# A change to a kernel

A Trainium2 kernel in raw Bass for eight cores. Each change is traced through the code before it is run; then its result is given, and at the end why.

## The inputs

From the reference program:

~~~python
D_MODEL = 1024
BATCH = 8
SEQ = 2048
DEPTH = 2
DEC_BATCH = 128
DEC_SEQ = 1
PAST_LEN = 16384
D_MIX = D_MODEL
D_A = 3 * D_MIX // 8
D_C = 3 * D_MIX // 8
D_B = D_MIX - D_A - D_C
POOL_WINDOWS = (2, 4, 8, 16)
N_POOL_GROUPS = len(POOL_WINDOWS)
POOL_GROUP_DIM = D_B // N_POOL_GROUPS
POOL_STATE = max(POOL_WINDOWS) - 1
CONV_A_WIDTH = 31
CONV_C_WIDTH = 3
D_IN = 2 * D_A + D_B + 3 * D_C
D_FF = 4 * D_MODEL
D_PLE = 256
EPS = 1e-6
def setup_inputs(seed: int = 0) -> dict:
    key = jax.random.key(seed)
    ks = jax.random.split(key, 32)
    f32 = jnp.float32
    nrm = lambda k, shape, s: jax.random.normal(k, shape, f32) * s
    return {
        "x_prompt": nrm(ks[0], (BATCH, SEQ, D_MODEL), 1.0),
        "x_sample": nrm(ks[1], (DEC_BATCH, DEC_SEQ, D_MODEL), 1.0),
        "state_conv_a": nrm(ks[2], (DEPTH, DEC_BATCH, CONV_A_WIDTH - 1, D_A), 1.0),
        "state_pool": nrm(ks[3], (DEPTH, DEC_BATCH, POOL_STATE, D_B), 1.0),
        "state_conv_c": nrm(ks[4], (DEPTH, DEC_BATCH, CONV_C_WIDTH - 1, D_C), 1.0),
        "p_prompt": nrm(ks[5], (DEPTH, BATCH, SEQ, D_PLE), 1.0),
        "p_sample": nrm(ks[6], (DEPTH, DEC_BATCH, DEC_SEQ, D_PLE), 1.0),
        "norm_mix_g": 1.0 + nrm(ks[7], (DEPTH, D_MODEL), 0.05),
        "w_in": nrm(ks[8], (DEPTH, D_MODEL, D_IN), D_MODEL ** -0.5),
        "conv_a_w": nrm(ks[9], (DEPTH, CONV_A_WIDTH, D_A), CONV_A_WIDTH ** -0.5),
        "conv_a_b": nrm(ks[10], (DEPTH, D_A), 0.02),
        "ln_a_g": 1.0 + nrm(ks[11], (DEPTH, D_A), 0.05),
        "ln_a_b": nrm(ks[12], (DEPTH, D_A), 0.02),
        "pool_w": nrm(ks[13], (DEPTH, N_POOL_GROUPS, POOL_GROUP_DIM, POOL_GROUP_DIM), POOL_GROUP_DIM ** -0.5),
        "pool_scale": 1.0 + nrm(ks[14], (DEPTH, D_B), 0.1),
        "conv_c_w": nrm(ks[15], (DEPTH, CONV_C_WIDTH, D_C), CONV_C_WIDTH ** -0.5),
        "w_out": nrm(ks[16], (DEPTH, D_MIX, D_MODEL), D_MIX ** -0.5),
        "norm_mlp_g": 1.0 + nrm(ks[17], (DEPTH, D_MODEL), 0.05),
        "w_up": nrm(ks[18], (DEPTH, D_MODEL, D_FF), D_MODEL ** -0.5),
        "w_down": nrm(ks[19], (DEPTH, D_FF, D_MODEL), D_FF ** -0.5),
        "norm_ple_g": 1.0 + nrm(ks[20], (DEPTH, D_MODEL), 0.05),
        "w_ple_gate": nrm(ks[21], (DEPTH, D_MODEL, D_MODEL), D_MODEL ** -0.5),
        "w_ple_proj": nrm(ks[22], (DEPTH, D_PLE, D_MODEL), D_PLE ** -0.5),
        "final_norm_g": 1.0 + nrm(ks[23], (D_MODEL,), 0.05),
    }
~~~

## The kernel

This version passes the check below. Parts that the changes do not touch are left out, as marked.

~~~python
import numpy as np
from contextlib import ExitStack
import concourse.bass as bass
import concourse.mybir as mybir
from concourse.bass_utils import run_bass_kernel_spmd
F32 = mybir.dt.float32
BF16 = mybir.dt.bfloat16
ALU = mybir.AluOpType
AF = mybir.ActivationFunctionType
AX = mybir.AxisListType
NCORES = 8
D = 1024
# ... lines 13 to 15 left out
SEGW = 1040
# ... lines 17 to 20 left out
DEPTH = 2
# ... lines 22 to 25 left out
NQ, NDM = 24, 5
# ... lines 27 to 31 left out
    def __init__(self, idx, seg, li, s0, ph, ns=0):
        self.idx, self.li, self.s0, self.ph, self.ns = idx, li, s0, ph, ns
        self.lo, self.wp = s0 * 128, ph * 128
        self.w, self.h0 = self.wp + ns, seg * 1024 + s0 * 128
SEG_TILES = [
# ... lines 37 to 39 left out
PASSES = [(l, seg) for l in range(DEPTH) for seg in range(2)]
LAST = len(PASSES) - 1
def phase_order(ph, n, tiles, s_tail=0, r_head=0):
# ... lines 43 to 50 left out
def pass_steps(n):
    l, seg = PASSES[n]
    tiles = SEG_TILES[seg]
    main = phase_order("out", 8, tiles, r_head=OUT_HEAD)
    main += phase_order("up", 32, tiles, r_head=UP_HEAD)
    for ph, m, t in phase_order("down", 8, tiles, s_tail=1):
# ... lines 57 to 62 left out
    after = [[] for _ in range(len(main) + 1)]
# ... lines 64 to 72 left out
    for i, (ph, m, t) in enumerate(main):
        if ph in norm_of and (ph != "ple" or n == LAST):
# ... lines 75 to 86 left out
            if done and kind == "ple" and n == LAST:
                for c in range(8):
                    at = main.index(("ple", c // 2, tiles[t.li - 1])) if t.li else place
# ... lines 90 to 120 left out
def later_steps(n):
    tiles, past = SEG_TILES[PASSES[n][1]], SEG_TILES[PASSES[n - 1][1]]
    out = [("u", "", 0, t) for t in tiles] + TAIL[n - 1] + [("u", "", 1, t) for t in tiles]
    rows = [("np", "ple", c, t) for t in past for c in range(8)]
# ... lines 125 to 131 left out
class Marks:
# ... lines 133 to 139 left out
    def inc(self, name, *key, by=1):
        self.now[name] = self.now.get(name, 0) + by
        self.made[(name,) + key] = self.now[name]
        return self.sem(name), by
    def dma(self, name, *key):
        return self.inc(name, *key, by=16)
# ... lines 146 to 150 left out
    def wait_ge(self, name, *key):
        v = self.marks.value((name,) + key)
        if self.past.get(name, 0) < v:
            self.eng.wait_ge(self.marks.sem(name), v)
            self.past[name] = v
# ... lines 156 to 165 left out
class Builder:
# ... lines 167 to 170 left out
    def dram_in(self, name, shape):
        return self.nc.dram_tensor(name, list(shape), F32, kind="ExternalInput").ap()
    def dram_out(self, name, shape):
        return self.nc.dram_tensor(name, list(shape), F32, kind="ExternalOutput").ap()
    def sb(self, name, shape, dt):
        return self.es.enter_context(self.nc.sbuf_tensor(name, list(shape), dt))
    def declare(self):
        di, do = self.dram_in, self.dram_out
        self.xt = di("xt", [128, 8, TP])
        self.pt = di("pt", [DEPTH, 128, 2, TP])
        self.prm = di("prm", [128, NPARAM])
# ... lines 182 to 188 stand in the diff
            "w_in": di("w_in", [DEPTH, 17, 128, 1024]), "w_out": di("w_out", [DEPTH, 8, 128, 1024]),
            "w_up": di("w_up", [DEPTH, 32, 128, 1024]), "w_down": di("w_down", [DEPTH, 32, 128, 1024]),
            "w_pg": di("w_pg", [DEPTH, 8, 128, 1024]), "w_pp": di("w_pp", [DEPTH, 4, 128, 512]),
# ... lines 192 to 202 left out
    def alloc(self):
        nc, sb = self.nc, self.sb
        self.M = Marks(nc, self.es, self.counted)
        self.H = sb("H", [128, 8, TP], F32)
        self.N = sb("N", [128, 8, SEGW], BF16)
        self.R = sb("R", [128, 32 * SEGW], BF16)
        self.HID = self.R[:, :].rearrange("p (c t) -> p c t", c=32)
        at = {"R": 0}
        def carve(home, shape, dt, lo=None):
            n = 1
            for s in shape:
                n *= s
            if lo is None:
                lo = at[home]
                at[home] = (lo + n * (4 if dt == F32 else 2) + 31) // 32 * 32
                assert at[home] <= 32 * SEGW * 2, (home, at[home])
            hi = lo + n * (4 if dt == F32 else 2)
            v = self.R[:, lo // 2:hi // 2]
            if dt == F32:
                v = v.bitcast(F32)
            if len(shape) == 2:
                v = v.rearrange("p (a b) -> p a b", a=shape[0])
# ... lines 225 to 234 stand in the diff
        self.XQ = [carve("R", [512], BF16, lo=sums + i * 1024) for i in range(12)]
        self.YM = carve("R", [NQ, 128], BF16, lo=at["R"])
        self.YSQ = carve("R", [NQ, 128], BF16)
        self.GQ = carve("R", [NQ, 4 + 128], BF16, lo=at["R"])
        self.V = carve("R", [10, 128], F32)
        self.T = carve("R", [8, 128], F32)
        self.SIG = [carve("R", [512], F32) for _ in range(2)]
        self.STA = carve("R", [3, 48], F32)
        self.STU = carve("R", [2, 32], F32)
        self.STV = carve("R", [3, 18], F32)
        self.SCC = carve("R", [3, NS_TOK, 2], F32)
# ... lines 246 to 259 left out
        self.PRM = sb("PRM", [128, NPARAM], F32)
# ... lines 261 to 265 left out
        self.BKF = sb("BKF", [128, 128], F32)
        self.BKB = sb("BKB", [128, 128], BF16)
        self.PW = sb("PW", [128, DEPTH, 2, 128], BF16)
        self.INVW = sb("INVW", [128, 2], F32)
        self.INVC = sb("INVC", [128, 2, 8, 2], F32)
        self.FIX = sb("FIX", [128, 8, 2], F32)
        self.RS = sb("RS", [128, SEGW], F32)
        self.ACC = self.RS[:, 0:512].rearrange("p (q m) -> p q m", q=4)
# ... lines 274 to 277 left out
        self.YAS = small[:, 0:48].rearrange("p (a b) -> p a b", a=3)
        self.TAS = small[:, 48:96].rearrange("p (a b) -> p a b", a=3)
# ... lines 280 to 286 stand in the diff
        self.bank_of = {}
        self.worder, self.wdone = [], {}
# ... lines 289 to 299 left out
        for n, (l, seg) in enumerate(PASSES):
# ... lines 301 to 322 left out
    def mix_order(self, n):
        seg = PASSES[n][1]
        tiles = SEG_TILES[seg]
        def gates(*ms):
# ... lines 327 to 333 stand in the diff
            out += ([("ln_s", 0, None)] if seg else []) + [("silu", 0, None)]
# ... lines 335 to 344 stand in the diff
        return self.UTW[n == 0][0:2]
    def window_rows(self, n):
        return self.UTW[n == 0][2:4]
    def col(self, at):
        return self.PRM[:, at:at + 1]
    def gain(self, kind, n, c):
        l = PASSES[n][0]
# ... lines 352 to 362 left out
    def pe_program(self):
        nc, M = self.nc, self.M
# ... lines 365 to 385 left out
        def project(key, freed_by, i, rhs, cols, order=range(8), k0=0):
            pb = bank(key, freed_by)
# ... lines 388 to 405 left out
        def sums(kind, n, c, t):
            at = self.sum_count.get((kind, n, t.idx), 0)
# ... lines 408 to 416 left out
            pb = self.PB[self.bank_of[("ss", kind, n, t.idx)]]
# ... lines 418 to 427 left out
            nc.tensor.matmul(pb[:, 0:t.w], self.ONB[:], q[:, 0:t.w],
                             start=(at == 0), stop=(at == 7 or added)).then_inc(*M.inc("sum", kind, n, c, t.idx))
# ... lines 430 to 435 left out
        def fresh_rows(t):
            def rows(k):
# ... lines 438 to 440 left out
        def a_step(n, what, kind, m, t):
# ... lines 442 to 445 left out
            elif what == "a":
                sg, sv = weight("w_in", n, 3 + m), weight("w_in", n, m)
                ag = ("ag", n, m, t.idx), ("sg", n, m, t.idx), sg
                av = ("av", n, m, t.idx), ("glu", n, m, t.idx), sv
# ... lines 450 to 461 left out
            elif what == "gate":
                gate(n - 1, m, t, False)
# ... lines 464 to 469 stand in the diff
                for dm in range(NDM):
                    ins = nc.tensor.matmul(pb[:, a * 128:(a + 1) * 128], self.DG[:, q, dm, :], self.GQ[:, q, 4 - dm:132 - dm],
                                           start=(dm == 0), stop=(dm == NDM - 1))
            ins.then_inc(*M.inc("mm", "conv", n, g))
        def ln_sums(n, g):
            if g == 0:
# ... lines 476 to 486 stand in the diff
                ins = nc.tensor.matmul(self.PB[self.bank_of[("ln_q", n)]][:, 0:128], self.BKB[:], self.YSQ[:, q, :],
                                       start=(q == 0), stop=(q == NQ - 1))
            if g == 5:
                ins.then_inc(*M.inc("mm", "ln_q", n))
        def ln_sums_samples(n):
            pb = bank(("ln_ss", n), ("xm_s", n))
# ... lines 493 to 496 left out
            pb = bank(("ln_qs", n), ("var_s", n))
# ... lines 498 to 501 left out
        def pool_map(n, tiles):
            for i in range(2):
                for t in tiles:
                    pb = bank(("pool", n, i, t.idx), ("mix_b", n, i, t.idx))
# ... lines 506 to 512 stand in the diff
                for t in SEG_TILES[PASSES[n][1]]:
                    gate(n, m, t, False)
        def mixing(n, seg):
            tiles = SEG_TILES[seg]
            def cc(j, t):
# ... lines 518 to 528 stand in the diff
            for j in range(3):
                for t in tiles:
                    if n > 0 or j > 0:
                        cc(j, t)
# ... lines 533 to 548 left out
        def out_rows(n, t):
            def rows(k):
                if k < 3:
                    pe.wait_ge("mix_a%d" % k, n)
                    if t.ns:
                        pe.wait_ge("mix_as", n, k)
                elif k < 5:
# ... lines 556 to 562 stand in the diff
            def groups(tile):
                return [(("out", n, c, tile.idx), ("h", "out", n, c, tile.idx), weight("w_out", n, c)) for c in range(OUT_HEAD)]
            if m >= OUT_HEAD:
# ... lines 566 to 573 left out
        def up(n, m, t):
            def rows(k):
# ... lines 576 to 583 left out
        def down(n, what, m, t):
# ... lines 585 to 588 left out
            pb = self.PB[self.bank_of[key]]
# ... lines 590 to 596 left out
        def gate(n, m, t, ahead):
            def rows(k):
                pe.wait_ge("n", "ple", n, k, t.idx)
                return self.NP[:, k, t.lo:t.lo + t.w]
            def proj(c):
                pe.wait_ge("pt_in", n)
                if n == LAST:
                    pe.wait_ge("last_pp")
                    pb = bank(("pp", n, c, t.idx), ("gated", n, c, t.idx))
# ... lines 606 to 644 left out
        for n, (l, seg) in enumerate(PASSES):
# ... lines 646 to 653 left out
    def act_program(self):
        nc, M = self.nc, self.M
        act = Side(M, nc.scalar)
        def psum(*key):
            act.wait_ge("mm", *key)
            return self.PB[self.bank_of[key]]
# ... lines 660 to 671 left out
        def inverse(kind, n, t):
            r = self.root(kind, n, t)
            act.wait_ge("sum", kind, n, self.sum_end[(kind, n, t.idx)], t.idx)
            pb = self.PB[self.bank_of[("ss", kind, n, t.idx)]]
# ... lines 676 to 684 left out
        def u_copy(n, i, t):
            pb = psum("u", n, i, t.idx)
# ... lines 687 to 706 left out
        def silu(n, l, j):
# ... lines 708 to 715 left out
            nc.scalar.activation(self.T[:], self.YQ[:, j * 8:j * 8 + 8, :], AF.Tanh).then_inc(*M.inc("th", n, j))
        def silu_samples(n, l):
            act.wait_ge("xn_s", n)
            for j in range(3):
# ... lines 720 to 723 left out
                nc.scalar.activation(self.TAS[:, j, :], ya, AF.Tanh).then_inc(*M.inc("th_s", n, j))
# ... lines 725 to 728 left out
        def mixing(n, l, seg):
            for what, j, t in self.mix_order(n):
# ... lines 731 to 734 left out
                elif what == "c":
                    cc = ring(self.SIG, self.sig_of, ("cc", n, j, t.idx))
                    nc.scalar.copy(cc[:, 0:t.w], psum("cc", n, j, t.idx)[:, 0:t.w]).then_inc(*M.inc("cc", n, j, t.idx))
# ... lines 738 to 744 left out
                    silu(n, l, j)
                elif what == "silu_s":
                    silu_samples(n, l)
# ... lines 748 to 754 stand in the diff
                square(kind, n, m, t)
            elif what == "norm":
# ... lines 757 to 761 left out
            elif what == "up":
# ... lines 763 to 765 left out
                pb = self.PB[self.bank_of[("up", n, m, t.idx)]]
                nc.scalar.activation(self.HID[:, m, t.lo:t.lo + t.w], pb[:, 0:t.w], AF.Square).then_inc(*M.inc("hid", n, m, t.idx))
            elif what in ("ple", "gate"):
                ple_tanh(n if what == "ple" else n - 1, m, t)
# ... lines 770 to 778 stand in the diff
            for what, kind, m, t in A_STEPS[n]:
                if what == "sq":
# ... lines 781 to 787 left out
                elif what == "a":
                    pb = psum("ag", n, m, t.idx)
                    s = ring(self.SIG, self.sig_of, ("glu", n, m, t.idx))
                    nc.scalar.activation(s[:, 0:t.w], pb[:, 0:t.w], AF.Tanh, scale=0.5).then_inc(*M.inc("sg", n, m, t.idx))
# ... lines 792 to 800 left out
    def dve_program(self):
        nc, M = self.nc, self.M
        dve = Side(M, nc.vector)
        def psum(*key):
            dve.wait_ge("mm", *key)
            return self.PB[self.bank_of[key]]
        count = [0]
        def chained(ins):
            count[0] += 1
            ins.then_inc(*M.inc("own", count[0]))
            dve.wait_ge("own", count[0])
# ... lines 812 to 815 left out
        def normed(kind, n, c, t):
# ... lines 817 to 819 left out
            scaled(kind, n, c, t, buf[:, c, t.lo:t.lo + t.w]).then_inc(*M.inc("n", kind, n, c, t.idx))
        def final(kind, n, c, t):
            scaled(kind, n, c, t, self.H[:, c, t.h0:t.h0 + t.w]).then_inc(*M.inc("fo", kind, n, c, t.idx))
        def build_diag(l, j, half=None):
            q, nq = (j * 8, 8) if half is None else (j * 8 + 4 * half, 4)
            ins = nc.vector.tensor_tensor(self.DG[:, q:q + nq, :, :].rearrange("p q d (r c) -> p (q d r) c", c=16),
                                          self.MSK[:].unsqueeze(1).broadcast_to([128, nq * 40, 16]),
                                          self.WT[:, q * 40:(q + nq) * 40].unsqueeze(2).broadcast_to([128, nq * 40, 16]), op=ALU.mult)
            if half != 0:
# ... lines 829 to 837 stand in the diff
            dve.wait_ge("sg", n, j, t.idx)
            av = psum("av", n, j, t.idx)
            if PASSES[n][1] == 1:
                nc.vector.scalar_tensor_tensor(
                    self.STA[:, j, t.s0 * 4:(t.s0 + t.ph) * 4].rearrange("p (s m) -> p s m", s=t.ph),
                    s[:, 0:t.wp].rearrange("p (s m) -> p s m", s=t.ph)[:, :, 124:128], 1.0,
                    av[:, 0:t.wp].rearrange("p (s m) -> p s m", s=t.ph)[:, :, 124:128], op0=ALU.add, op1=ALU.mult)
# ... lines 845 to 853 stand in the diff
            chained(nc.vector.scalar_tensor_tensor(self.YAS[:, j, :], self.STA[:, j, 32:48], self.CAWT[:, j, 30:31],
                                                   self.YAH[:, j, :], op0=ALU.mult, op1=ALU.add))
            nc.vector.tensor_scalar(self.YAS[:, j, :], self.YAS[:, j, :], self.col(P_CAB + l * 3 + j), None, op0=ALU.add
# ... lines 857 to 860 left out
        def histories(n, part):
            dve.wait_ge("hist_in", n, part)
            for j in (0, 1) if part == 0 else (2,):
                rows = self.HIST[:, j % 2, :, :]
# ... lines 865 to 874 left out
        def conv_out(n, l, g):
            nc.vector.tensor_tensor(self.YQ[:, g * 4:g * 4 + 4, :], psum("conv", n, g)[:].rearrange("p (q m) -> p q m", q=4),
                                    self.PRM[:, P_QB + l * 24 + g * 4:P_QB + l * 24 + g * 4 + 4].unsqueeze(2).broadcast_to([128, 4, 128]),
                                    op=ALU.add).then_inc(*M.inc("yq", n, g))
# ... lines 879 to 882 left out
        def centred(n, j):
            y = self.YQ[:, j * 8:j * 8 + 8, :]
            mean = psum("ln_s", n)[:, 0:128]
            nc.vector.tensor_tensor(y, y, mean.unsqueeze(1).broadcast_to([128, 8, 128]), op=ALU.subtract).then_inc(*M.inc("xm", n, j))
        def normalised(n, j):
# ... lines 888 to 890 left out
            nc.vector.tensor_tensor(y, y, self.RSTD.unsqueeze(1).broadcast_to([128, 8, 128]), op=ALU.mult).then_inc(*M.inc("xn", n, j))
        def gated_a(n, j):
            dve.wait_ge("th", n, j)
            nc.vector.scalar_tensor_tensor(self.YM[:, j * 8:j * 8 + 8, :], self.T[:], 1.0, self.YQ[:, j * 8:j * 8 + 8, :],
                                           op0=ALU.add, op1=ALU.mult).then_inc(*M.inc("ym", n, j))
        def samples_centred(n):
            dve.wait_ge("m2_s", n)
            mean = psum("ln_ss", n)[:, 0:16]
            nc.vector.scalar_tensor_tensor(self.LNS[:, 1, :], psum("ln_qs", n)[:, 0:16], float(D) / DA, self.LNS[:, 0, :],
                                           op0=ALU.mult, op1=ALU.subtract).then_inc(*M.inc("var_s", n))
            nc.vector.tensor_tensor(self.YAS[:], self.YAS[:], mean.unsqueeze(1).broadcast_to([128, 3, 16]), op=ALU.subtract
                                    ).then_inc(*M.inc("xm_s", n))
        def samples_norm(n):
            dve.wait_ge("xm_s", n)
            dve.wait_ge("rstd_s", n)
            nc.vector.tensor_tensor(self.YAS[:], self.YAS[:], self.LNS[:, 1, :].unsqueeze(1).broadcast_to([128, 3, 16]), op=ALU.mult
                                    ).then_inc(*M.inc("xn_s", n))
# ... lines 908 to 927 stand in the diff
                chained(ins)
                chained(nc.vector.tensor_tensor(self.FIX[:], sums[:, :, 2:4], self.INVC[:, i, :, :], op=ALU.mult))
                ins = nc.vector.tensor_tensor(out[:, :, 0:2], self.FIX[:], u[:, :, 2:4], op=ALU.subtract)
            ins.then_inc(*M.inc("pld", n, i))
        def gated_x(n, j, t):
            cc = self.SIG[self.sig_of[("cc", n, j, t.idx)][0]]
            dve.wait_ge("cc", n, j, t.idx)
            cx = psum("cx", n, j, t.idx)
            if t.ns:
                nc.vector.tensor_tensor(self.STV[:, j, 2:18], cx[:, t.wp:t.w], cc[:, t.wp:t.w], op=ALU.mult)
# ... lines 938 to 943 stand in the diff
                nc.vector.memset(self.V[:, 0:2, 0:1], 0.0)
                nc.vector.tensor_copy(self.VC[:, j, :], self.V[:, 8:10, 127])
            else:
                nc.vector.tensor_copy(self.V[:, 0:2, 0:1], self.VC[:, j, :].unsqueeze(2))
                nc.vector.tensor_copy(self.STV[:, j, 0:2], self.V[:, 8:10, 127]).then_inc(*M.inc("stv", n, j))
            chained(nc.vector.tensor_copy(self.V[:, 0:2, 1:128], self.V[:, 8:10, 0:127]))
            acc = self.RS[:, 0:1024].rearrange("p (s m) -> p s m", s=8)
            chained(nc.vector.tensor_scalar(acc, self.V[:, 2:10, :], w2, None, op0=ALU.mult))
            chained(nc.vector.scalar_tensor_tensor(acc, self.V[:, 1:9, :], w1, acc, op0=ALU.mult, op1=ALU.add))
            ins = nc.vector.scalar_tensor_tensor(acc, self.V[:, 0:8, :], w0, acc, op0=ALU.mult, op1=ALU.add)
            if seg == 1:
                v0, v1, v2 = self.SCC[:, j, :, 0], self.SCC[:, j, :, 1], self.STV[:, j, 2:18]
                a = self.RS[:, 1024:1040]
                chained(nc.vector.tensor_scalar(a, v2, w2, None, op0=ALU.mult))
# ... lines 958 to 966 stand in the diff
            g = self.SIG[self.sig_of[("ple", n, m, t.idx)][0]][:, 0:t.w]
            h = self.H[:, m, t.h0:t.h0 + t.w]
# ... lines 969 to 972 left out
            nc.vector.scalar_tensor_tensor(h, g, 0.5, h, op0=ALU.mult, op1=ALU.add).then_inc(*M.inc("h", "ple", n, m, t.idx))
        def gates(n, *ms):
            for m in ms if n >= 0 else []:
                for t in SEG_TILES[PASSES[n][1]]:
# ... lines 977 to 986 stand in the diff
                if n > 0 and g < len(SEG_TILES[1 - seg]):
                    gated_ple(n - 1, 1, SEG_TILES[1 - seg][g])
                if seg == 1 and g == 4:
                    states(n, l, 2)
                if n == 0 and g == 3:
# ... lines 992 to 1017 stand in the diff
            gated_a(n, 2)
            if seg == 1:
                samples_gated(n)
# ... lines 1021 to 1024 left out
        def step(n, what, kind, m, t):
# ... lines 1026 to 1035 left out
            elif what == "out":
                h = self.H[:, m, t.h0:t.h0 + t.w]
                nc.vector.tensor_tensor(h, h, psum("out", n, m, t.idx)[:, 0:t.w], op=ALU.add).then_inc(*M.inc("h", "out", n, m, t.idx))
            elif what == "up":
                pb = psum("up", n, m, t.idx)[:, 0:t.w]
                nc.vector.tensor_scalar(pb, pb, 0.0, None, op0=ALU.max).then_inc(*M.inc("relu", n, m, t.idx))
            elif what == "hi":
                r = self.root("mlp", n, t)
                pb = psum("down", n, m, t.idx)[:, 0:t.w]
# ... lines 1045 to 1047 left out
                nc.vector.tensor_tensor(h, h, pb, op=ALU.add).then_inc(*M.inc("h", "down", n, m, t.idx))
# ... lines 1049 to 1072 left out
        for n, (l, seg) in enumerate(PASSES):
# ... lines 1074 to 1105 left out
    def pool_program(self):
        nc, M = self.nc, self.M
        pool = Side(M, nc.gpsimd)
        count = [0]
        def load(i):
            name, n, at = self.worder[i]
# ... lines 1112 to 1117 left out
        def load_p(n):
# ... lines 1119 to 1124 left out
            lo, wide = seg * 1024, SEGW if seg else 1024
            nc.gpsimd.dma_start(out=self.PT[:, :, 0:wide], in_=self.pt[l][:, :, lo:lo + wide]).then_inc(*M.dma("pt_in", n))
        def chained(ins):
            count[0] += 1
            ins.then_inc(*M.inc("pool_own", count[0]))
            pool.wait_ge("pool_own", count[0])
        def windows(n, i):
# ... lines 1132 to 1148 left out
            ins = nc.gpsimd.tensor_tensor(t4[w, 0:2, 1:130], t2[w, 0:2, 1:130], t2[w, 6:8, 0:129], op=ALU.add)
# ... lines 1150 to 1154 left out
            nc.gpsimd.tensor_copy(t4[0:64, :, 2:130], t2[0:64, :, 2:130]).then_inc(*M.inc("tw", n, i))
        def add_conv(n):
            pool.wait_ge("yq", n, 1)
            chained(nc.gpsimd.tensor_tensor(self.ACC, self.YQ[:, 0:4, :], self.YQ[:, 4:8, :], op=ALU.add))
            for g in (2, 3):
                pool.wait_ge("yq", n, g)
                chained(nc.gpsimd.tensor_tensor(self.ACC, self.ACC, self.YQ[:, g * 4:g * 4 + 4, :], op=ALU.add))
            pool.wait_ge("yq", n, 4)
            nc.gpsimd.tensor_tensor(self.ACC, self.ACC, self.YQ[:, 16:20, :], op=ALU.add).then_inc(*M.inc("ln_acc", n))
        def add_squares(kind, n, c, t):
            acc = (self.RS if kind == "mlp" else self.NXS)[:, t.lo:t.lo + t.w]
# ... lines 1166 to 1169 left out
            if kind == "nx" and c == 0 and n > 0:
                pool.wait_ge("mm", "pp", n - 1, 7, SEG_TILES[PASSES[n - 1][1]][-1].idx)
            if c == 0:
                ins = nc.gpsimd.tensor_copy(acc, sq)
            else:
                pool.wait_ge("pooled", kind, n, c - 1, t.idx)
                ins = nc.gpsimd.tensor_tensor(sq if c == 7 else acc, acc, sq, op=ALU.add)
# ... lines 1177 to 1183 left out
                elif what == "sq" and kind in POOLED:
                    added.setdefault(behind, []).append((kind, n, m, t))
        pool.wait_ge("x_in0_t0")
# ... lines 1187 to 1192 stand in the diff
        begin = [self.worder.index(("w_in", n, 6)) for n in range(LAST + 1)]
        for i in range(NSLOT, len(self.worder)):
            name, n, at = self.worder[i]
            if name == "w_down" and at == 24:
                load_p(n)
            if name == "w_down" and at == 8 and n == LAST:
                pool.wait_ge("mm", "up", n, 31, SEG_TILES[PASSES[n][1]][-1].idx)
                for k in range(4):
                    nc.gpsimd.dma_start(out=self.PPL[:, k, :, :], in_=self.wd["w_pp"][PASSES[n][0], k].rearrange("p (k n) -> p k n", k=4)
# ... lines 1202 to 1210 stand in the diff
                if i == self.worder.index(("w_in", conv, 11)) + NSLOT:
                    add_conv(conv)
            load(i)
            for squares in added.get(i, []):
                add_squares(*squares)
        for what, kind, m, t in STEPS[LAST] + TAIL[LAST]:
            if what == "fo" and kind == "fin" and t.li == 0:
                pool.wait_ge("rs", kind, LAST, t.idx)
                h = self.H[:, m, t.h0:t.h0 + t.w]
                chained(nc.gpsimd.tensor_tensor(h, h, self.root(kind, LAST, t), op=ALU.mult))
                nc.gpsimd.tensor_scalar(h, h, self.gain(kind, LAST, m), None, op0=ALU.mult
                                        ).then_inc(*M.inc("fo_pool", kind, LAST, m, t.idx))
    def sp_program(self):
        nc, M = self.nc, self.M
        sp = Side(M, nc.sync)
        def load_x(t):
            for c in range(0, 8, 1 if t.idx else 2):
# ... lines 1228 to 1240 stand in the diff
            sp.wait_ge("ym", n, j)
# ... lines 1242 to 1248 stand in the diff
            nc.sync.dma_start(out=self.npp[l], in_=self.STU[:, :, 0:16]).then_inc(*M.dma("so_out", n, 2))
            nc.sync.dma_start(out=self.npn[l], in_=self.STU[:, :, 16:32]).then_inc(*M.dma("so_out", n, 3))
            sp.wait_ge("stv", n, 2)
            sp.wait_ge("v", n, 2, SEG_TILES[1][-1].idx)
            nc.sync.dma_start(out=self.ncp[l], in_=self.STV[:, :, 0:2]).then_inc(*M.dma("so_out", n, 4))
            nc.sync.dma_start(out=self.ncn[l], in_=self.STV[:, :, 2:18]).then_inc(*M.dma("so_out", n))
        load_x(SEG_TILES[0][0])
        nc.sync.dma_start(out=self.BKF[:], in_=self.blk).then_inc(*M.dma("blk_in"))
        nc.sync.dma_start(out=self.MSK[:], in_=self.msk).then_inc(*M.dma("blk_in"))
        nc.sync.dma_start(out=self.WT, in_=self.wt[0]).then_inc(*M.dma("wt_in", 0))
        load_x(SEG_TILES[0][1])
        for n, (l, seg) in enumerate(PASSES):
            if seg == 1:
                sp.wait_ge("mm", "down", n - 1, 7, SEG_TILES[0][-1].idx)
                nc.sync.dma_start(out=self.SCC[:], in_=self.scct[l]).then_inc(*M.dma("st_in", n))
# ... lines 1264 to 1269 left out
            if seg == 1:
                sp.wait_ge("ya_s", n, 2)
                nc.sync.dma_start(out=self.nap[l], in_=self.STA[:, :, 0:32]).then_inc(*M.dma("so_out", n, 0))
                nc.sync.dma_start(out=self.nan[l], in_=self.STA[:, :, 32:48]).then_inc(*M.dma("so_out", n, 1))
            for j in range(3):
                shuffle_back(n, j)
            if n == 0:
                sp.wait_ge("mm", "cb", 0, 2, SEG_TILES[0][-1].idx)
# ... lines 1278 to 1281 left out
            if n == 1:
                sp.wait_ge("pooled", "nx", 1, 7, norm_tiles(1)[-1].idx)
                nc.sync.dma_start(out=self.WT, in_=self.wt[1]).then_inc(*M.dma("wt_in", 1))
            if seg == 0:
                sp.wait_ge("pooled", "nx", n, 7, norm_tiles(n)[-1].idx)
                if n == 2:
                    sp.wait_ge("ya_s", 1, 2)
                nc.sync.dma_start(out=self.CAWT[:], in_=self.caw[:, l]).then_inc(*M.dma("hist_in", n, "w"))
# ... lines 1290 to 1326 left out
def kernel(x_prompt, x_sample, state_conv_a, state_pool, state_conv_c, p_prompt, p_sample,
# ... lines 1328 to 1347 left out
    prm = np.concatenate([chunks(norm_mix_g, 8), chunks(norm_mlp_g, 8), chunks(norm_ple_g, 8), chunks(f(final_norm_g)[None], 8),
# ... lines 1349 to 1387 left out
    def rows(a):
# ... lines 1389 to 1403 left out
~~~

## The check

Each version is built for the chip and then run in the instruction-level simulator with its race detector on. The run must end, and the outputs must be finite and agree with the reference within bounds. A version can fail by a data race, a semaphore race, a deadlock, NaN or inf, wrong values, a read of memory that it has not written, or a refusal by the build. The simulator fills memory that was never written with NaN and refuses most reads of bytes that still belong to an earlier tile.

## Change 1, to the kernel above

~~~diff
--- before.py
+++ after.py
@@ -182,7 +182,7 @@
         self.caw = di("caw", [128, DEPTH, 3, 31])
         self.wt = di("wt", [DEPTH, 128, NQ * NDM * 8])
         self.blk = di("blk", [128, 128]); self.msk = di("msk", [128, 16])
-        self.gd = self.nc.dram_tensor("gd", [LAST + 1, 3, 128 * 8 * 132], BF16).ap()
+        self.gd = self.nc.dram_tensor("gd", [LAST + 1, 3, 128 * 1024], BF16).ap()
         self.yd = self.nc.dram_tensor("yd", [LAST + 1, 3, 128 * 1024], BF16).ap()
         self.pw = di("pw", [128, DEPTH, 2, 128])
         self.wd = {
@@ -225,10 +225,10 @@
             if len(shape) == 3:
                 v = v.rearrange("p (a b c) -> p a b c", a=shape[0], b=shape[1])
             return v
-        self.GLU = carve("R", [3, 8, 132], BF16)
-        early = at["R"] = self.mix_at(8) * 2
+        self.MIX = carve("R", [8, SEGW], BF16)
         self.NP = carve("R", [8, SEGW], BF16)
         sums = at["R"]
+        early = 8 * SEGW * 2
         self.UTW = {first: [carve("R", [8, 130], F32, lo=(early if first else sums) + i * 4160) for i in range(4)]
                     for first in (True, False)}
         self.YQ = carve("R", [NQ, 128], F32)
@@ -280,7 +280,7 @@
         self.LNS = small[:, 128:160].rearrange("p (a b) -> p a b", a=2)
         self.SMT = small[:, 160:192].rearrange("p (a b) -> p a b", a=2)
         self.YSS = self.SQ[1][:, 384:432].rearrange("p (a b) -> p a b", a=3)
-        self.GC = sb("GC", [128, 3, 8, 4], BF16)
+        self.GC = sb("GC", [128, NQ, 4], BF16)
         self.VC = sb("VC", [128, 3, 2], F32)
         self.UC = sb("UC", [128, 2, 8, 2], F32)
         self.PB = [self.es.enter_context(nc.psum_tensor("pb%d" % i, [128, 512], F32)) for i in range(8)]
@@ -327,7 +327,7 @@
             return [("gate", m, t) for m in ms for t in SEG_TILES[PASSES[n - 1][1]]] if n else []
         out = [("square", g, None) for g in range(6)]
         if n == 0:
-            out[4:4] = [("c", 0, t) for t in tiles]
+            out[0:0] = [("c", 0, t) for t in tiles]
             out += [("ln", 0, None), ("silu", 0, None)]
         else:
             out += [("c", 0, tiles[0]), ("ln", 0, None)] + [("c", 0, t) for t in tiles[1:]]
@@ -335,10 +335,6 @@
         out += [("c", 1, tiles[0]), ("silu", 1, None)] + [("c", 1, t) for t in tiles[1:]] + [("silu", 2, None)]
         out += [("silu_s", 0, None)] if seg else []
         return out + [("c", 2, t) for t in tiles] + [("pool", 0, None)] + gates(2, 3, 4, 5)
-    def mix_at(self, k):
-        return k * SEGW if k < 3 else 3 * 8 * 132 + (k - 3) * SEGW
-    def mix(self, k):
-        return self.R[:, self.mix_at(k):self.mix_at(k) + SEGW]
     def slot(self, i):
         return self.WS[i % NSLOT] if i >= 0 else self.WX[-1 - i]
     def u_rows(self, n):
@@ -464,6 +460,7 @@
         def conv(n, g):
             pb = bank(("conv", n, g), ("yq", n, g))
             pe.wait_ge("diag", PASSES[n][0], g // 2)
+            pe.wait_ge("glu_past", n)
             pe.wait_ge("gq%d" % (g // 2), n)
             for a in range(4):
                 q = g * 4 + a
@@ -476,11 +473,15 @@
                 bank(("ln_s", n), ("xm", n, 2), keep=True)
                 bank(("ln_q", n), ("var", n), keep=True)
             pe.wait_ge("ysq", n, g)
+            if n > 0 and g == 5:
+                pe.wait_ge("ln_acc", n)
+            rows = [self.YQ[:, q, :] for q in range(g * 4, g * 4 + 4)]
+            if n > 0:
+                rows = [self.ACC[:, a, :] for a in range(4)] + rows if g == 5 else []
+            for a, row in enumerate(rows):
+                ins = nc.tensor.matmul(self.PB[self.bank_of[("ln_s", n)]][:, 0:128], self.BKF[:], row,
+                                       start=(a == 0 and (n > 0 or g == 0)), stop=(g == 5 and a == len(rows) - 1))
             if g == 5:
-                pe.wait_ge("ln_acc", n)
-                for a in range(8):
-                    row = self.ACC[:, a, :] if a < 4 else self.YQ[:, 16 + a, :]
-                    ins = nc.tensor.matmul(self.PB[self.bank_of[("ln_s", n)]][:, 0:128], self.BKF[:], row, start=(a == 0), stop=(a == 7))
                 ins.then_inc(*M.inc("mm", "ln_s", n))
             for a in range(4):
                 q = g * 4 + a
@@ -506,7 +507,7 @@
                     pe.wait_ge("pld", n, i)
                     if t.ns:
                         pe.wait_ge("pls", n, i)
-                    nc.tensor.matmul(pb[:, 0:t.w], self.PW[:, PASSES[n][0], i, :], self.mix(3 + i)[:, t.lo:t.lo + t.w],
+                    nc.tensor.matmul(pb[:, 0:t.w], self.PW[:, PASSES[n][0], i, :], self.MIX[:, 3 + i, t.lo:t.lo + t.w],
                                      start=True, stop=True).then_inc(*M.inc("mm", "pool", n, i, t.idx))
         def gates(n, *ms):
             for m in ms if n >= 0 else []:
@@ -518,11 +519,10 @@
                 project(("cc", n, j, t.idx), ("cc", n, j, t.idx), weight("w_in", n, 11 + j), mix_rows(n, t), t.w)
             def cx(j, t):
                 project(("cx", n, j, t.idx), ("v", n, j, t.idx), weight("w_in", n, 14 + j), mix_rows(n, t), t.w)
+            for t in tiles if n == 0 else []:
+                cc(0, t)
+                cx(0, t)
             for g in range(6):
-                if n == 0 and g == 4:
-                    for t in tiles:
-                        cc(0, t)
-                        cx(0, t)
                 conv(n, g)
                 if g >= 2:
                     ln_sums(n, g - 2)
@@ -556,7 +556,7 @@
                     pe.wait_ge("mix_b", n, k - 3, t.idx)
                 else:
                     pe.wait_ge("mix_c", n, k - 5, t.idx)
-                return self.mix(k)[:, t.lo:t.lo + t.w]
+                return self.MIX[:, k, t.lo:t.lo + t.w]
             return rows
         def out(n, m, t):
             tiles = SEG_TILES[PASSES[n][1]]
@@ -748,7 +748,7 @@
                 elif what == "pool":
                     for i in range(2):
                         for tt in SEG_TILES[seg]:
-                            nc.scalar.activation(self.mix(3 + i)[:, tt.lo:tt.lo + tt.w], psum("pool", n, i, tt.idx)[:, 0:tt.w],
+                            nc.scalar.activation(self.MIX[:, 3 + i, tt.lo:tt.lo + tt.w], psum("pool", n, i, tt.idx)[:, 0:tt.w],
                                                  AF.Copy, scale=self.col(P_PSC + l * 2 + i)).then_inc(*M.inc("mix_b", n, i, tt.idx))
         def step(n, what, kind, m, t):
             if what == "sq":
@@ -770,9 +770,9 @@
                 if what == "ple" and m == 7 and t is SEG_TILES[1][-1]:
                     warm(AF.Ln)
         t = SEG_TILES[0][0]
+        nc.scalar.dma_start(out=self.PRM[:], in_=self.prm).then_inc(*M.dma("prm_in"))
         for c in range(1, 8, 2):
             nc.scalar.dma_start(out=self.H[:, c, t.h0:t.h0 + t.w], in_=self.xt[:, c, t.h0:t.h0 + t.w]).then_inc(*M.dma("x_in%d_t0" % c))
-        nc.scalar.dma_start(out=self.PRM[:], in_=self.prm).then_inc(*M.dma("prm_in"))
         act.wait_ge("consts")
         nc.scalar.activation(self.CST[:, 2:3], self.CST[:, 1:2], AF.Ln).then_inc(*M.inc("table"))
         for n, (l, seg) in enumerate(PASSES):
@@ -829,9 +829,9 @@
                 ins.then_inc(*M.inc("diag", l, j))
         def past(n, seg):
             if seg == 0:
-                ins = nc.vector.memset(self.GLU[:, :, :, 0:4], 0.0)
+                ins = nc.vector.memset(self.GQ[:, :, 0:4], 0.0)
             else:
-                ins = nc.vector.tensor_copy(self.GLU[:, :, :, 0:4], self.GC[:])
+                ins = nc.vector.tensor_copy(self.GQ[:, :, 0:4], self.GC[:])
             ins.then_inc(*M.inc("glu_past", n))
         def glu(n, j, t):
             s = self.SIG[self.sig_of[("glu", n, j, t.idx)][0]]
@@ -845,9 +845,8 @@
             if t.ns:
                 nc.vector.scalar_tensor_tensor(self.STA[:, j, 32:48], s[:, t.wp:t.w], 1.0, av[:, t.wp:t.w],
                                                op0=ALU.add, op1=ALU.mult)
-            nc.vector.scalar_tensor_tensor(self.GLU[:, j, t.s0:t.s0 + t.ph, 4:132], s[:, 0:t.wp].rearrange("p (s m) -> p s m", s=t.ph), 1.0,
-                                           av[:, 0:t.wp].rearrange("p (s m) -> p s m", s=t.ph), op0=ALU.add, op1=ALU.mult
-                                           ).then_inc(*M.inc("glu", n, j, t.idx))
+            nc.vector.scalar_tensor_tensor(self.MIX[:, j, t.lo:t.lo + t.wp], s[:, 0:t.wp], 1.0, av[:, 0:t.wp],
+                                           op0=ALU.add, op1=ALU.mult).then_inc(*M.inc("glu", n, j, t.idx))
         def states(n, l, j):
             dve.wait_ge("glu", n, j, SEG_TILES[1][-1].idx)
             chained(nc.vector.tensor_scalar(self.STA[:, j, :], self.STA[:, j, :], 0.5, None, op0=ALU.mult))
@@ -908,20 +907,20 @@
         def samples_gated(n):
             for j in range(3):
                 dve.wait_ge("th_s", n, j)
-                nc.vector.scalar_tensor_tensor(self.mix(j)[:, 1024:1040], self.TAS[:, j, :], 1.0, self.YAS[:, j, :],
+                nc.vector.scalar_tensor_tensor(self.MIX[:, j, 1024:1040], self.TAS[:, j, :], 1.0, self.YAS[:, j, :],
                                                op0=ALU.add, op1=ALU.mult).then_inc(*M.inc("mix_as", n, j))
         def pool_samples(n):
             for i in range(2):
                 dve.wait_ge("us", n, i, SEG_TILES[1][-1].idx)
                 chained(nc.vector.tensor_tensor(self.SMT[:, 0, :], self.SSS[:, i, :], self.STU[:, i, 16:32], op=ALU.add))
-                nc.vector.scalar_tensor_tensor(self.mix(3 + i)[:, 1024:1040], self.SMT[:, 0, :], self.INVW[:, i:i + 1], self.STU[:, i, 16:32],
+                nc.vector.scalar_tensor_tensor(self.MIX[:, 3 + i, 1024:1040], self.SMT[:, 0, :], self.INVW[:, i:i + 1], self.STU[:, i, 16:32],
                                                op0=ALU.mult, op1=ALU.subtract).then_inc(*M.inc("pls", n, i))
                 dve.wait_ge("pls", n, i)
         def window_means(n, seg, i):
             u = self.u_rows(n)[i]
             dve.wait_ge("tw", n, i)
             sums = self.window_rows(n)[1]
-            out = self.mix(3 + i)[:, 0:1024].rearrange("p (s m) -> p s m", s=8)
+            out = self.MIX[:, 3 + i, 0:1024].rearrange("p (s m) -> p s m", s=8)
             ins = nc.vector.scalar_tensor_tensor(out, sums[:, :, 2:130], self.INVW[:, i:i + 1], u[:, :, 2:130],
                                                  op0=ALU.mult, op1=ALU.subtract)
             if seg == 0:
@@ -938,6 +937,9 @@
             cx, cc = (a[:, 0:t.wp].rearrange("p (s m) -> p s m", s=t.ph) for a in (cx, cc))
             nc.vector.tensor_tensor(self.V[:, 2 + t.s0:2 + t.s0 + t.ph, :], cx, cc, op=ALU.mult).then_inc(*M.inc("v", n, j, t.idx))
         def conv_c(n, l, seg, j):
+            conv_c_rows(n, l, seg, j)
+            conv_c_products(n, seg, j)
+        def conv_c_rows(n, l, seg, j):
             w0, w1, w2 = (self.col(P_CCW + l * 9 + k * 3 + j) for k in range(3))
             dve.wait_ge("v", n, j, SEG_TILES[seg][-1].idx)
             if seg == 0:
@@ -958,9 +960,10 @@
                 chained(nc.vector.scalar_tensor_tensor(a, v1, w1, a, op0=ALU.mult, op1=ALU.add))
                 ins = nc.vector.scalar_tensor_tensor(a, v0, w0, a, op0=ALU.mult, op1=ALU.add)
             chained(ins)
+        def conv_c_products(n, seg, j):
             for t in SEG_TILES[seg]:
                 cb = psum("cb", n, j, t.idx)
-                nc.vector.tensor_tensor(self.mix(5 + j)[:, t.lo:t.lo + t.w], cb[:, 0:t.w], self.RS[:, t.lo:t.lo + t.w], op=ALU.mult
+                nc.vector.tensor_tensor(self.MIX[:, 5 + j, t.lo:t.lo + t.w], cb[:, 0:t.w], self.RS[:, t.lo:t.lo + t.w], op=ALU.mult
                                         ).then_inc(*M.inc("mix_c", n, j, t.idx))
             dve.wait_ge("mix_c", n, j, SEG_TILES[seg][-1].idx)
         def gated_ple(n, m, t):
@@ -977,10 +980,15 @@
                     gated_ple(n, m, t)
         def mixing(n, l, seg):
             tiles = SEG_TILES[seg]
+            if n == 0:
+                for t in tiles:
+                    gated_x(n, 0, t)
+                conv_c_rows(n, l, seg, 0)
             for g in range(6):
                 if g == 4 and seg == 0:
-                    dve.wait_ge("glu", n, 2, tiles[-1].idx)
-                    nc.vector.tensor_copy(self.GC[:], self.GLU[:, :, :, 128:132]).then_inc(*M.inc("gc", n))
+                    for j in range(3):
+                        dve.wait_ge("gq%d" % j, n)
+                    nc.vector.tensor_copy(self.GC[:], self.GQ[:, :, 128:132]).then_inc(*M.inc("gc", n))
                 if g == 0 and n > 0:
                     dve.wait_ge("pld", n, 0)
                 conv_out(n, l, g)
@@ -992,26 +1000,31 @@
                     window_means(n, seg, 1)
             if seg == 0:
                 dve.wait_ge("gc", n)
-            gated_x(n, 0, tiles[0])
+            if n > 0:
+                gated_x(n, 0, tiles[0])
             variance(n)
             for j in range(3):
                 centred(n, j)
             if seg == 1:
                 samples_centred(n)
-            for t in tiles[1:]:
-                gated_x(n, 0, t)
+            if n > 0:
+                for t in tiles[1:]:
+                    gated_x(n, 0, t)
+            else:
+                conv_c_products(n, seg, 0)
             for j in range(3):
                 normalised(n, j)
             if seg == 1:
                 samples_norm(n)
             if seg == 1:
                 pool_samples(n)
-            conv_c(n, l, seg, 0)
-            if n == 0:
-                window_means(n, seg, 0)
+            if n > 0:
+                conv_c(n, l, seg, 0)
             gated_a(n, 0)
             gated_x(n, 1, tiles[0])
             gated_a(n, 1)
+            if n == 0:
+                window_means(n, seg, 0)
             for t in tiles[1:]:
                 gated_x(n, 1, t)
             conv_c(n, l, seg, 1)
@@ -1187,6 +1200,7 @@
         for i in range(NSLOT):
             load(i)
         nc.gpsimd.dma_start(out=self.PW[:], in_=self.pw).then_inc(*M.dma("pw_in"))
+        pool.wait_ge("x_in3_t1")
         for at in (11, 14, 8, 12, 15, 9, 13, 16, 10):
             nc.gpsimd.dma_start(out=self.WX[at - 8], in_=self.wd["w_in"][0, at].rearrange("p (k n) -> p k n", k=8)
                                 ).then_inc(*M.dma("wx%d" % (at - 8)))
@@ -1202,9 +1216,6 @@
                                         ).then_inc(*M.dma("last_pp"))
             if i - 10 in begin:
                 windows(begin.index(i - 10), 1)
-                if i - 10 == begin[0]:
-                    pool.wait_ge("tw", 0, 1)
-                    add_conv(0)
             if i - 14 in begin:
                 windows(begin.index(i - 14), 0)
             for conv in range(1, LAST + 1):
@@ -1228,13 +1239,12 @@
                 nc.sync.dma_start(out=self.H[:, c, t.h0:t.h0 + t.w], in_=self.xt[:, c, t.h0:t.h0 + t.w]
                                   ).then_inc(*(M.dma("x_in%d_t%d" % (c, t.idx)) if t.idx < 2 else M.dma("x_in_t%d" % t.idx)))
         def shuffle_out(n, j):
-            sp.wait_ge("glu_past", n)
             sp.wait_ge("glu", n, j, SEG_TILES[PASSES[n][1]][-1].idx)
             nc.sync.dma_start(out=self.gd[n, j].rearrange("(s p m) -> p s m", s=8, p=128),
-                              in_=self.GLU[:, j, :, :]).then_inc(*M.dma("gd%d" % j, n))
+                              in_=self.MIX[:, j, 0:1024].rearrange("p (s m) -> p s m", s=8)).then_inc(*M.dma("gd%d" % j, n))
         def shuffle_in(n, j):
             sp.wait_ge("gd%d" % j, n)
-            nc.sync.dma_start(out=self.GQ[:, j * 8:j * 8 + 8, :], in_=self.gd[n, j].rearrange("(p q m) -> p q m", p=128, q=8)
+            nc.sync.dma_start(out=self.GQ[:, j * 8:j * 8 + 8, 4:132], in_=self.gd[n, j].rearrange("(p q m) -> p q m", p=128, q=8)
                               ).then_inc(*M.dma("gq%d" % j, n))
         def shuffle_back(n, j):
             yd = self.yd[n, j]
@@ -1242,7 +1252,7 @@
             nc.sync.dma_start(out=yd.rearrange("(p q m) -> p q m", p=128, q=8), in_=self.YM[:, j * 8:j * 8 + 8, :]
                               ).then_inc(*M.dma("yd", n, j))
             sp.wait_ge("yd", n, j)
-            nc.sync.dma_start(out=self.mix(j)[:, 0:1024].rearrange("p (s m) -> p s m", s=8),
+            nc.sync.dma_start(out=self.MIX[:, j, 0:1024].rearrange("p (s m) -> p s m", s=8),
                               in_=yd.rearrange("(s p m) -> p s m", s=8, p=128)).then_inc(*M.dma("mix_a%d" % j, n))
         def new_states(n, l):
             sp.wait_ge("stu", n, 1)
~~~

### Trace

1. The hunks in order:
- `gd` shrinks from 128*8*132 to 128*1024 elements per (pass, j).
- `GLU` and `mix_at` go. `MIX` [8, 1040] BF16 is carved from byte 0 of `R`, and `early` becomes 16640.
- `GC` changes from [128, 3, 8, 4] to [128, 24, 4].
- `mix_order`: for n == 0, the `c` copies of j = 0 move from before square 4 to the front.
- `mix(k)` helpers are removed, and reads become `self.MIX[:, k, ...]`.
- PE `conv` gains a wait on `glu_past`.
- `ln_sums`: n == 0 accumulates `YQ` rows for every g without `ACC`, while n > 0 keeps `ACC`.
- PE `mixing`: for n == 0, `cc(0, t)` and `cx(0, t)` move ahead of the conv loop.
- ACT: the `PRM` load is issued before the x loads.
- DVE `past` writes `GQ[:, :, 0:4]`, and `glu` writes `MIX[:, j, ...]`.
- `conv_c` is split into `conv_c_rows` and `conv_c_products`.
- DVE `mixing`: for n == 0, `gated_x` and `conv_c_rows` of j = 0 run before the conv loop, `window_means(0)` moves, and the `GC` copy reads `GQ` behind `gq0..2`.
- Pool: a wait on `x_in3_t1` is added and `add_conv(0)` removed.
- SP: `shuffle_out` loses its `glu_past` wait, and `shuffle_in` fills only columns 4:132.

2. Space in `R`. `MIX` is 8*1040*2 = 16640 bytes, a multiple of 32. `NP` takes 16640 to 33280 and `YQ` 24*128*4 = 12288 to 45568. `YM` is given `lo=at["R"]`, so it does not advance. `YSQ` takes 45568 to 51712. `GQ` is given `lo=at["R"]`, so it is 51712 to 51712 + 24*132*2 = 58048 and does not advance either. `V` starts at 51712 and ends at 56832, `T` ends at 60928, the two `SIG` buffers at 65024, `STA` at 65600, `STU` at 65856, `STV` at 66080 (padded), and `SCC` at 66464. The limit is 32*1040*2 = 66560, so the sum fits by 96 bytes. It also shows that `V` lies on the first 5120 bytes of `GQ`, that is on q = 0 to 18 and part of q = 19.

3. The shuffle through DRAM. `shuffle_out` writes row s*128 + p of 128 elements. `shuffle_in` reads partition P = row // 8 and q = row % 8, so P = 16s + p // 8 and q = p % 8. Each row carries one (s, channel). Formerly rows had 132 columns, the first four being history. Now rows have 128, landing in `GQ` 4:132, and columns 0:4 come from `past`. Does `GC` suit that layout? It is copied from `GQ[:, :, 128:132]` and put back in `GQ[:, :, 0:4]` on the same P and q. The layout closes. The DMA row sizes also agree, 1024 elements per partition on both sides.

4. Does `glu` into `MIX` clash with the shuffle back or the samples? `glu` writes columns up to 1024 of rows 0 to 2. `gd` reads them, and `mix_a` writes them after `ym`, which follows conv, which follows `gq`, which follows `gd`. The samples use 1024:1040. Closed by that chain.

5. `ln_sums`, n == 0. For g = 0, a = 0 has `start`; later g continue; g = 5, a = 3 has `stop`. The interleaved `ln_q` sum uses another kept bank, so a start in one cannot clear the other: the Trainium skill's PSUM page says a first matmul clears only its own 2 KiB bank. Rows 0 to 23 are all summed. For n > 0, g = 5 takes four `ACC` rows and `YQ` 20 to 23; with `ACC` summing 0 to 19 that is complete. For n > 0 and g < 5, `rows` is empty and nothing is issued; the `ins` that g = 5 increments is set in the loop. Closed.

6. Early `c` copies on PE, ACT and DVE for n == 0. PE issues `cc(0, t)` and `cx(0, t)`, ACT copies `cc` first, and DVE runs `gated_x`, which waits `cc` and the `cx` matmul. The three orders match, so no cycle arises there. Whether `cb(0, ...)` comes early enough for the moved products stands in lines left out.

7. What does the early `gated_x` write? The line is `self.V[:, 2 + t.s0:2 + t.s0 + t.ph, :]`, bytes 1024 to 5120 of the `GQ` area over the tiles of segment 0. Then `conv_c_rows` writes `self.V[:, 0:2, 0:1]` and `self.V[:, 0:2, 1:128]`, bytes 0 to 1024. Formerly these came after `conv_out(n, l, 5)`. That line waits for `psum("conv", n, 5)`, and TensorE finishes matmuls in program order, so every conv read of `GQ` was over. Now they come before `conv_out(0, l, 0)`.

8. Is there an order between these `V` writes and the use of `GQ` in pass 0? Writers of `GQ` are `past` (DVE) and `shuffle_in` (SP DMA); its readers are PE `conv` and the `GC` copy. `shuffle_in` shows one wait, `sp.wait_ge("gd%d" % j, n)`, which comes from `glu`. Its callers are left out. Could a hidden SP wait on `v` of pass 0 come before them? In the passing version `gated_x(0, 0, ...)` followed the conv outputs, which need `gq`, so such a wait would have been a cycle. The diff adds none. In the other direction, `gated_x` waits `cc` and the `cx` matmul, and PE issues both before any `conv`, hence before its wait on `gq`. The helper lines of `gated_x` that are printed contain no wait on `gq`. So the DMA into `GQ` for j = 0 (q 0 to 7, bytes 0 to 2112), for j = 1 and for j = 2 (up to q 19) is unordered with the `V` writes.

9. Could an accidental order save it, either way? If the DMA lands first, `V` overwrites GLU rows that conv has yet to read: `conv(0, 0)` waits `diag`, `glu_past` and `gq0`, none of which follows `V`, and PE reads `GQ[:, 0, ...]` while DVE may write. If `V` lands first, nothing holds the DMA off until `conv_c_rows` has read `V[:, 2:10, :]`. A bank wait on `v` could delay some later conv, but it cannot delay the DMA, whose chain is `glu`, `gd`, `gq`. The clash is on every partition, since `V` and `GQ` are both 128 partitions wide.

10. `past` in pass 0. The passing SP waited `glu_past` before `shuffle_out`, and `mixing` does not call it, so it ran ahead of `mixing` on DVE. The zeros in `GQ[:, q, 0:4]` are therefore also overwritten by `V` for q up to 19. Even a lucky DMA order leaves float bytes of `V` where the left edge of the convolution expects zeros, so values would be wrong as well.

11. Remaining places. In passes 1 to 3 the order of `V` after conv is kept by `if n > 0`. `past` now writes bytes that hold HID chunks 24 to 27 of the previous pass; its caller and guards are left out. `x_in3_t1` is made by `load_x` for t.idx = 1 with step 1, so the pool wait has a producer. The `PRM` reorder only changes issue order, and its semaphore stays `prm_in`. The `RS` use between `conv_c_rows` and `conv_c_products` depends on left-out lines.

12. Weighing. The aliasing of `V` and `GQ` is fixed by the carve lines, and moving `gated_x` and `conv_c_rows` ahead of conv in pass 0 removes the only order between them. The unordered DMA write and DVE write (and PE read) exist on every schedule, and a race detector should report them before outputs are compared. The overwritten zeros would be the next fault, as wrong values. The forecast is a data race on the `GQ`/`V` bytes in the first pass.

Verdict before the run: it fails with a data race (chance of passing: 4 in 100).

### Result

The version failed with a data race.

~~~text
RaceCondition: Single-core race (core 0)
WRITE(R) without proper synchronization with prior op WRITE(R) that updates s_gq0 to 16, but this WRITE only waited on s_gq0 >= 0. The prior op is SDMA packets on HWDGE queue of SP (qSPDynamicHW) engines 0,1,2,3,4,5,6,7,8,9,10,11,12,13,14,15 (#17 on engine 0).
Prior Instruction I-16581 :  SP DMACopy out=[dt.bfloat16@R_set+25860:[[33280, 128], [132, 8], [1, 128]]] in=[dt.bfloat16@gd_set:[[128, 1024], [1, 1], [1, 128]]] queue=qSPDynamicHW mode=Copy oob_is_err=True cce_op=AluOpType.bypass single_packet=False ant_dge_precooked=False  update:S[s_gq0]+=16
Current Instruction I-12754 : DVE TensorTensor out=[dt.float32@R_set+13184:[[16640, 128], [1, 512]]] in=[dt.float32@pb3_set:[[512, 128], [1, 512]], dt.float32@R_set+15232:[[16640, 128], [1, 512]]] op=AluOpType.mult  update:S[s_v]++1
~~~

## Trying a fix

Steps 7 to 9 found this fault: `R_set+13184` in fp32 is byte 52736, `V` row 2, and `R_set+25860` in bf16 is byte 51720, `GQ` column 4. The DVE write waited only for `s_gq0 >= 0`. The early rows need storage outside live `GQ`; `MIX` rows 5 to 7 serve.

~~~diff
--- before.py
+++ after.py
@@ -227,4 +227,5 @@
             return v
         self.MIX = carve("R", [8, SEGW], BF16)
+        self.VE = carve("R", [10, 128], F32, lo=5 * SEGW * 2)
         self.NP = carve("R", [8, SEGW], BF16)
         sums = at["R"]
@@ -336,4 +337,6 @@
         out += [("silu_s", 0, None)] if seg else []
         return out + [("c", 2, t) for t in tiles] + [("pool", 0, None)] + gates(2, 3, 4, 5)
+    def v_rows(self, n, j):
+        return self.VE if n == 0 and j == 0 else self.V
     def slot(self, i):
         return self.WS[i % NSLOT] if i >= 0 else self.WX[-1 - i]
@@ -936,22 +939,23 @@
                 nc.vector.tensor_tensor(self.STV[:, j, 2:18], cx[:, t.wp:t.w], cc[:, t.wp:t.w], op=ALU.mult)
             cx, cc = (a[:, 0:t.wp].rearrange("p (s m) -> p s m", s=t.ph) for a in (cx, cc))
-            nc.vector.tensor_tensor(self.V[:, 2 + t.s0:2 + t.s0 + t.ph, :], cx, cc, op=ALU.mult).then_inc(*M.inc("v", n, j, t.idx))
+            nc.vector.tensor_tensor(self.v_rows(n, j)[:, 2 + t.s0:2 + t.s0 + t.ph, :], cx, cc, op=ALU.mult).then_inc(*M.inc("v", n, j, t.idx))
         def conv_c(n, l, seg, j):
             conv_c_rows(n, l, seg, j)
             conv_c_products(n, seg, j)
         def conv_c_rows(n, l, seg, j):
+            v = self.v_rows(n, j)
             w0, w1, w2 = (self.col(P_CCW + l * 9 + k * 3 + j) for k in range(3))
             dve.wait_ge("v", n, j, SEG_TILES[seg][-1].idx)
             if seg == 0:
-                nc.vector.memset(self.V[:, 0:2, 0:1], 0.0)
-                nc.vector.tensor_copy(self.VC[:, j, :], self.V[:, 8:10, 127])
+                nc.vector.memset(v[:, 0:2, 0:1], 0.0)
+                nc.vector.tensor_copy(self.VC[:, j, :], v[:, 8:10, 127])
             else:
-                nc.vector.tensor_copy(self.V[:, 0:2, 0:1], self.VC[:, j, :].unsqueeze(2))
-                nc.vector.tensor_copy(self.STV[:, j, 0:2], self.V[:, 8:10, 127]).then_inc(*M.inc("stv", n, j))
-            chained(nc.vector.tensor_copy(self.V[:, 0:2, 1:128], self.V[:, 8:10, 0:127]))
+                nc.vector.tensor_copy(v[:, 0:2, 0:1], self.VC[:, j, :].unsqueeze(2))
+                nc.vector.tensor_copy(self.STV[:, j, 0:2], v[:, 8:10, 127]).then_inc(*M.inc("stv", n, j))
+            chained(nc.vector.tensor_copy(v[:, 0:2, 1:128], v[:, 8:10, 0:127]))
             acc = self.RS[:, 0:1024].rearrange("p (s m) -> p s m", s=8)
-            chained(nc.vector.tensor_scalar(acc, self.V[:, 2:10, :], w2, None, op0=ALU.mult))
-            chained(nc.vector.scalar_tensor_tensor(acc, self.V[:, 1:9, :], w1, acc, op0=ALU.mult, op1=ALU.add))
-            ins = nc.vector.scalar_tensor_tensor(acc, self.V[:, 0:8, :], w0, acc, op0=ALU.mult, op1=ALU.add)
+            chained(nc.vector.tensor_scalar(acc, v[:, 2:10, :], w2, None, op0=ALU.mult))
+            chained(nc.vector.scalar_tensor_tensor(acc, v[:, 1:9, :], w1, acc, op0=ALU.mult, op1=ALU.add))
+            ins = nc.vector.scalar_tensor_tensor(acc, v[:, 0:8, :], w0, acc, op0=ALU.mult, op1=ALU.add)
             if seg == 1:
                 v0, v1, v2 = self.SCC[:, j, :, 0], self.SCC[:, j, :, 1], self.STV[:, j, 2:18]
~~~

`VE` takes bytes 10400 to 15520, inside `MIX` rows 5 to 7. In pass 0 those rows are first needed by `conv_c_products`, behind the chained reads of `VE`, so neither `GQ` nor its zeros are touched and the space total stays. The risks are a left-out view on those bytes, `RS` being live across `variance`, and the order of `cb` on TensorE. They are real but the printed code gives no sign of them. Chance of passing: 66 in 100.

The patched version passed the check.

The run confirms that `VE` can lie on `MIX` rows 5 to 7 in pass 0, and that neither a left-out view of those bytes, nor `RS` held across `variance`, nor the order of `cb` fails the check; the patched version was not run on a chip. The patch cures the fault by separating the bytes. It adds no wait and keeps the early `gated_x` and `conv_c_rows`. The printed lines show no other place to mend.

## Why change 1 failed

The deciding rule comes from the code and the message: two overlapping writes from different queues need an order between them, here by a wait or a chain of waits, in one direction or the other.

Before the change, `gated_x(n, 0, tiles[0])` stood after `conv_out` of group 5. That line waits for the last conv matmul, which is itself behind the `gq` waits, so `V` took over the bytes only when `GQ` was done.

A chip can be harmed too: `V` can overwrite rows that `conv` has yet to read, or the DMA, on its own queue, can overwrite `V` before `conv_c_rows` has read it.

The trace in hindsight. Step 8 decided it, using the overlap from step 2 and the order from step 7; these hold.

The result settles step 8's doubt about a hidden wait: none orders the reported pair.

Step 10's second fault, the lost zeros in `GQ[:, :, 0:4]`, is likely but was not run to its values; the patched version lacks it, since `VE` misses `GQ`. Its order for `past` rested partly on callers left out. The left-out guards in step 11 and the `cb` and `RS` questions are settled only as far as the patched version ran clean.

To carry over. When work is moved in a kernel that carves scratch buffers at explicit offsets, compute the byte ranges of each moved read and write. Check that an order, such as a wait, an explicit drain or a chain of these, still holds between each of them and every conflicting access to the same bytes by another engine, a DMA or the same engine, whichever buffer name that access uses.
